# Two-layer mixer with GLA, retention, LRU and Hyena long convolution

A Trainium2 kernel in Tile, and a series of changes to it. Each change is traced through the code, then its result is given.

The kernel runs a two-layer network over 9 tiles of 128 tokens, 8 of the sample and 1 of the prompt. `phase0` builds the Hyena filters and the normalised, modulated, transposed input; `phase1` runs the gated-linear-attention and retention heads; `phase2` projects them and adds the gated residual; `phase3` runs the LRU and Hyena blocks; `phase4` projects again and finishes the output. Many matmul operands are split into a high and a low F32R part and multiplied as three products that accumulate in PSUM, which VectorE and ScalarE then read. Intermediates pass between phases through DRAM tiles such as `h_dram`, `y_dram`, `row_dram` and `x_dram`. Semaphores follow from the tracked reads and writes of each tile, while `issue_after`, `high_priority` and manual edges only shape the issue order.

## The inputs

The reference program's inputs, by name, type and shape:

~~~text
x_prompt: float32 [1, 128, 1024]
x_sample: float32 [1, 1024, 1024]
c: float32 [1, 1024]
state_gla: float32 [1, 1, 2, 4, 128, 256]
state_ret: float32 [1, 1, 2, 4, 128, 256]
state_lru: float32 [1, 1, 2, 1024]
c_ctx: float32 [1024]
norm_g: float32 [2, 1024]
w_mod: float32 [2, 1024, 3072]
b_mod: float32 [2, 3072]
ab_w_in: float32 [1, 1024, 6176]
ab_gate_w2: float32 [1, 2, 16, 512]
ab_gate_b: float32 [1, 2, 512]
ab_head_g: float32 [1, 2048]
ab_w_out: float32 [1, 2048, 1024]
cd_w_in: float32 [1, 1024, 6144]
hy_short_w: float32 [1, 3, 3072]
hy_short_b: float32 [1, 3072]
hy_w1: float32 [1, 33, 64]
hy_b1: float32 [1, 64]
hy_freq1: float32 [1, 64]
hy_w2: float32 [1, 64, 64]
hy_b2: float32 [1, 64]
hy_freq2: float32 [1, 64]
hy_w3: float32 [1, 64, 4096]
hy_b3: float32 [1, 4096]
hy_skip: float32 [1, 2, 1024]
lru_conv_w: float32 [1, 4, 1024]
lru_conv_b: float32 [1, 1024]
lru_w_r: float32 [1, 2, 8, 128, 128]
lru_b_r: float32 [1, 2, 1024]
lru_w_i: float32 [1, 2, 8, 128, 128]
lru_b_i: float32 [1, 2, 1024]
lru_lambda: float32 [1, 2, 1024]
cd_w_out: float32 [1, 2048, 1024]
final_g: float32 [1024]
~~~

## The kernel

This version passes the check below. Parts that the changes do not touch are left out, as marked.

~~~python
import math
from contextlib import ExitStack
import numpy as np
import concourse.bass as bass
import concourse.tile as tile
from concourse import mybir
F32 = mybir.dt.float32
F32R = mybir.dt.float32r
I32 = mybir.dt.int32
AF = mybir.ActivationFunctionType
OP = mybir.AluOpType
PSUM = bass.MemoryType.PSUM
DRAM = bass.MemoryType.DRAM
P = 128
D = 1024
KT = D // P
EARLY = 3
SEQ = 128
DEC = 1024
NT = 9
TOK = NT * P
CH = 384
EPS = 1e-6
DK = 128
DV = 256
NH = 4
PAD = 1159
CW = 1156
PO = 1027
# ... lines 30 to 32 left out
RMAGIC = 12582912.0
# ... lines 34 to 36 left out
FSIGN = {1: -1, 2: -1, 3: 1, 4: -1, 5: -1, 6: 1, 7: 1}
ISIGN = {1: 1, 2: -1, 3: -1, 4: -1, 5: 1, 6: 1, 7: -1}
LEAF = {1: 0, 3: 2, 5: 4, 7: 6, 2: 10, 4: 12, 6: 14}
COLS = {}
# ... lines 41 to 51 left out
def constants():
# ... lines 53 to 97 left out
    def feats(L):
        t = np.linspace(0.0, 1.0, L, dtype=np.float32)
        f = np.linspace(1e-4, 15, 16, dtype=np.float32)
        ang = (np.float32(2.0 * math.pi / L) * np.arange(L, dtype=np.float32))[:, None] * f[None]
        return t, np.concatenate([t[:, None], np.cos(ang), -np.sin(ang)], axis=-1).astype(np.float32)
# ... lines 103 to 134 left out
    out = {
# ... lines 136 to 140 left out
        "k_delta": np.tile(deltas[None], (P, 1)),
# ... lines 142 to 147 left out
class Step:
    def __init__(self, tc, i, o):
# ... lines 150 to 152 left out
        dr = self.st.enter_context(tc.tile_pool(name="dr", bufs=1, space=DRAM))
        self.h_dram = dr.tile([2, KT, P, 20 * P], F32, name="h_dram")
        self.y_dram = dr.tile([TOK, 2 * D], F32, name="y_dram")
        self.x_dram = dr.tile([TOK, D], F32, name="x_dram")
        self.yT_dram = dr.tile([16, P, TOK], F32, name="yT_dram")
        self.row_dram = dr.tile([2, P, CH], F32, name="row_dram")
        self.h1_dram = dr.tile([3, P, KT, CH], F32, name="h1_dram")
        self.pc = self.st.enter_context(tc.tile_pool(name="pc", bufs=1, side="left"))
# ... lines 161 to 163 left out
    def pool(self, st, name, bufs=1, side="left", space=None):
        kw = {"space": space} if space else {"side": side}
        return st.enter_context(self.tc.tile_pool(name=name, bufs=bufs, **kw))
    def t(self, pool, shape, tag, dt=F32, bufs=None):
        self.uid += 1
        kw = {"bufs": bufs} if bufs else {}
        return pool.tile(shape, dt, name=f"{tag}_{self.uid}", tag=tag, **kw)
    def act(self, out, in_, f, scale=1.0, bias=0.0, **kw):
        return self.nc.scalar.activation(out, in_, f, bias=bias, scale=scale, **kw)
    def tt(self, out, a, b, op):
        return self.nc.vector.tensor_tensor(out=out, in0=a, in1=b, op=op)
    def ts(self, out, a, s1, op0, s2=None, op1=None):
        if op1 is None:
            return self.nc.vector.tensor_scalar(out=out, in0=a, scalar1=s1, scalar2=None, op0=op0)
        return self.nc.vector.tensor_scalar(out=out, in0=a, scalar1=s1, scalar2=s2, op0=op0, op1=op1)
    def stt(self, out, a, s, op0, b, op1):
        return self.nc.vector.scalar_tensor_tensor(out=out, in0=a, scalar=s, in1=b, op0=op0, op1=op1)
    def mm(self, out, l, r, start=True, stop=True):
        self.last_mm = self.nc.tensor.matmul(out, l, r, start=start, stop=stop)
        return self.last_mm
    def tr(self, out, in_):
        return self.nc.tensor.transpose(out, in_, self.ident)
    def ld(self, out, in_):
        return self.nc.sync.dma_start(out, in_)
    def sto(self, out, in_):
        return self.nc.sync.dma_start(out, in_)
    def sto2(self, out, in_):
        return self.nc.gpsimd.dma_start(out, in_)
    def col(self, name, j=0, n=1):
        a = COLS[name][0] + j
        return self.cols[:, a:a + n]
    def rstd(self, pool, ms, shape, tag, scale=1.0):
        w = self.t(pool, [shape[0], 3, shape[1]], tag + "w")
        v, r, q = (w[:, k] for k in range(3))
# ... lines 198 to 205 left out
    def setup(self, po):
        i, pc = self.i, self.pc
        self.cond = po.tile([P, KT, 32], F32, name="cond")
        self.nc.gpsimd.memset(self.cond, 0.0)
        self.cols = pc.tile([P, 240], F32, name="cols")
        self.modA = pc.tile([P, 2, 2, KT], F32, name="modA")
        self.modB = pc.tile([P, 2, 2, KT], F32, name="modB")
        with ExitStack() as st:
            p = self.pool(st, "su", side="right")
            ps = self.pool(st, "sups", space=PSUM)
            sc = p.tile([16, P], F32, name="sc")
# ... lines 217 to 220 left out
            c = p.tile([P, 16], F32, name="cc")
            self.nc.vector.tensor_copy(c, pt[:, :16])
            l = [p.tile([P, 16], F32, name=f"cl{k}") for k in range(2)]
# ... lines 224 to 248 left out
    def silu_sig(self, a, l, x):
        self.act(a, x, AF.Abs)
        self.act(a, a, AF.Exp, scale=-1.0)
        self.act(l, a, AF.Ln, bias=1.0)
        self.stt(a, x, 0.0, OP.min, l, OP.subtract)
        self.act(a, a, AF.Exp)
    def modulation(self, layer, p, psm, pw, more=None):
        i = self.i
        acc = self.t(psm, [P, 2, 512], "mod")
        row = self.t(p, [P, 2, CH], "rows")
        bias = [None]
        def load_bias(src, tag):
            b_ = bias[0] = self.t(src, [P, 2, CH], tag)
            self.nc.gpsimd.memset(b_, 0.0)
# ... lines 263 to 272 left out
        def load():
            k, j = todo[len(ws)]
            src, tag, bufs = (more, "wm", 6) if more and len(ws) % 10 < 6 else (pw, "wr", 4)
            w = self.t(src, [P, n * CH], tag, bufs=bufs)
            self.nc.gpsimd.dma_start(w, i["w_mod"][layer, k * P:(k + 1) * P, j * CH:(j + n) * CH])
            ws.append(w)
# ... lines 279 to 291 left out
        for b in range(2):
            self.tt(row[:, b], acc[:, b, :CH], bias[0][:, b], OP.add)
            if b:
                self.sto(self.row_dram[layer], row[:, b])
        mt = self.t(p, [P, 18, 2], "modT")
        for b, n in ((0, 4), (1, 2)):
            pt = acc[:, b, :96 * n].rearrange("p (j c) -> p j c", j=3)
            for q in range(3):
                self.nc.tensor.transpose(pt[:, q], row[:32 * n, b, q * P:(q + 1) * P], self.ident[:32 * n, :32 * n])
            self.nc.vector.tensor_copy(
                mt[:, 12 * b:12 * b + 3 * n, :].rearrange("p (g j) r -> p j g r", j=3),
                pt.rearrange("p j (g r) -> p j g r", g=n)[:, :, :, 0:2])
        for r in range(2):
            self.nc.vector.tensor_copy(self.modB[:, layer, r], mt[:, 0:8, r])
            self.stt(self.modA[:, layer, r], mt[:, 8:16, r], 1.0, OP.add, self.col("norm_g", 8 * layer, 8), OP.mult)
    def gate_row(self, layer, r, p, ps, tag="po", gate=None):
        row = self.t(p, [P, CH], "row")
        self.ld(row, self.row_dram[layer])
        gate = self.t(*gate or (p, [P, D], "gate"))
        sel = self.t(self.pw, [P, D], "wl")[:, :4 * P].rearrange("p (g c) -> p g c", g=4)
        self.nc.gpsimd.memset(sel, 0.0)
        for g in range(1, 4):
            self.nc.vector.tensor_copy(sel[:, g], self.ident[:, 32 * g + r:32 * g + r + 1].to_broadcast([P, P]))
        for g in range(1, 4):
            pg = self.t(ps, [P, 512], tag)
            self.mm(pg[:, :CH], sel[:, g], row)
            s = CH * (4 + g)
            lo = max(s, 2 * D)
            self.nc.scalar.copy(gate[:, lo - 2 * D:s + CH - 2 * D], pg[:, lo - s:CH])
        return gate
    def norm_tile(self, p, x, junk, out, tag="n"):
        ss = self.t(p, [P, 1], tag + "ss")
        self.act(junk, x, AF.Square, accum_out=ss)
        r = self.rstd(p, ss, [P, 1], tag, 1.0 / D)
        if out is None:
            self.act(x, x, AF.Copy, scale=r)
        else:
            self.ts(out, x, r, OP.mult)
    def mod_transpose(self, ps, layer, t, xn, dst):
        r = 1 if t == NT - 1 else 0
        for half in range(2):
            pt = self.t(ps, [P, 512], "tr")
            for q in range(4):
                k = 4 * half + q
                self.tr(pt[:, q * P:(q + 1) * P], xn[:, k * P:(k + 1) * P])
            for q in range(4):
                k = 4 * half + q
                self.act(dst[:, k, :], pt[:, q * P:(q + 1) * P], AF.Identity, scale=self.modA[:, layer, r, k:k + 1],
                         bias=self.modB[:, layer, r, k:k + 1])
    def split(self, hi, lo, x):
        self.nc.scalar.copy(hi, x)
        self.tt(lo, x, hi.bitcast(F32), OP.subtract)
    def fold(self, p, v, out, tag):
        k = self.t(p, v.shape, tag)
        self.ts(k, v, 1.0 / (2 * math.pi), OP.mult, RMAGIC, OP.add)
        self.ts(k, k, RMAGIC, OP.subtract)
        self.stt(v, k, -PI2A, OP.mult, v, OP.add)
        self.stt(v, k, -PI2B, OP.mult, v, OP.add)
        self.ts(v, v, 3.1415925, OP.min, -3.1415925, OP.max)
        self.sins.append(self.act(out, v, AF.Sin))
    def table(self, name, after):
        ins = self.nc.scalar.preload_act_table_set(name)
        for a in after:
            self.tc.add_manual_dep(
                ins.ins, a.ins.name,
                mybir.DependencyInfo(mybir.DependencyClass.NoSync, mybir.DependencyReason.DATA),
                reason="table")
        return ins
    def mlp_loads(self, pt):
# ... lines 361 to 365 left out
        self.ident = self.pc.tile([P, P], F32, name="ident")
# ... lines 367 to 376 left out
    def filter_mlp(self, p, pt, ps, loads):
# ... lines 378 to 384 left out
        GA = self.t(p, [P, 2 * n + P], "GA", F32R)
        GB = self.t(p, [P, 2 * n + P], "GB", F32R)
# ... lines 387 to 389 left out
        hc = self.t(pt, [P, 4], "hc")
        self.nc.vector.tensor_copy(hc, pv[:, :4])
        for q in (0, 2):
            self.tt(hc[:, q:q + 1], hc[:, q:q + 1], hc[:, q + 1:q + 2], OP.mult)
        def parts(dst, src):
            self.nc.scalar.copy(GA[:, dst], src)
            self.nc.scalar.copy(GB[:64, dst], src[:64])
            self.tt(GA[64:, dst], src[64:], GA[64:, dst].bitcast(F32), OP.subtract)
        g1 = self.t(pt, [P, 2 * m], "g1")
        self.nc.gpsimd.memset(g2[:, n:], 0.0)
        for c in range(2):
            s = slice(c * m, (c + 1) * m)
            pm = self.t(ps, [P, 512], "tr")
            for e in range(2):
                self.mm(pm[64 * e:64 * e + 64, :m], w1, ft[:, (2 * e + c) * m:(2 * e + c + 1) * m])
            v = self.t(pt, [P, m], "sv", bufs=2)
            self.act(v, pm[:, :m], AF.Identity, scale=hc[:, 1:2], bias=hc[:, 0:1])
            self.fold(pt, v, g1[:, s], "sk")
        for e in range(2):
            h = slice(64 * e, 64 * e + 64)
            for c in range(2):
                pm = self.t(ps, [P, 512], "tr")
                self.mm(pm[:, :m], w2[h].rearrange("p a c -> p (a c)"), g1[h, c * m:(c + 1) * m])
                v = self.t(pt, [P, m], "sv", bufs=2)
                self.act(v, pm[:, :m], AF.Identity, scale=hc[:, 3:4], bias=hc[:, 2:3])
                lo, hi = (2 * e + c) * m, (2 * e + c + 1) * m
                self.fold(pt, v, g2[:, lo:hi], "sk")
                if lo == 0:
                    self.nc.vector.tensor_copy(g2[:, n:n + 1], g2[:, 0:1])
                    parts(slice(DEC, n + DEC + 1, n), g2[:, n + 1:n + 3])
                    parts(slice(2 * n, 2 * n + P), g2[:, n:])
                for z, (a, b) in enumerate(((lo, min(hi, DEC)), (DEC, hi))):
                    if a >= b:
                        continue
                    at = DEC * z
                    parts(slice(a + at, b + at), g2[:, a:b])
                    L, a = (SEQ, max(a, DEC + 1)) if z else (DEC, max(a, 1))
                    at = 2 * L + 1 + 3 * DEC * z
                    parts(slice(at - b, at - a), g2[:, a:b][:, ::-1])
        with self.tc.issue_after(self.late.ins):
            self.nc.gpsimd.dma_start(GB[64:], i["k_ones"])
        return GA, GB
    def butterfly(self, p, L, x, C):
        self.butterfly_even(p, L[1], x, C)
        self.butterfly_odd(p, L[0], x, C)
    def butterfly_even(self, p, E, xe, C):
        tt, stt = self.tt, self.stt
        A, S, M = OP.add, OP.subtract, OP.mult
        s4 = self.t(p, [P, 4, C], "bs")
        d4 = self.t(p, [P, 4, C], "bd")
        tt(s4, xe[:, 0:4], xe[:, 4:8], A)
        tt(d4, xe[:, 0:4], xe[:, 4:8], S)
        tt(E[:, 0:2], s4[:, 0:2], s4[:, 2:4], A)
        tt(E[:, 4:6], s4[:, 0:2], s4[:, 2:4], S)
        mp = self.t(p, [P, 2, C], "bu")
        tt(mp[:, 0], d4[:, 1], d4[:, 3], S)
        tt(mp[:, 1], d4[:, 1], d4[:, 3], A)
        stt(E[:, 2:4], mp, R2, M, d4[:, 0:4:2], A)
        stt(E[:, 6:8], mp, -R2, M, d4[:, 0:4:2], A)
    def butterfly_odd(self, p, L, xo, C):
        tt, stt = self.tt, self.stt
        A, S, M = OP.add, OP.subtract, OP.mult
# ... lines 452 to 473 left out
    def leaf(self, out_r, out_i, L, k):
        fw = self.fw
        L, E = L
# ... lines 477 to 491 left out
    def windows(self, pt, g):
        C = 256
        if g == 0:
            self.negt = pt.tile([P, 18], F32, name="negt")
            self.ld(self.negt, self.i["k_negt"])
        self.delta = self.t(pt, [P, C], "delta")
        self.ld(self.delta, self.i["k_delta"][:, g * C:(g + 1) * C])
        self.win = self.t(pt, [P, 18, C], "win")
        if g:
            self.window(0, 18)
    def window(self, a, b):
        for q in range(a, b):
            self.act(self.win[:, q], self.delta, AF.Exp, scale=self.negt[:, q:q + 1])
    def filter_weights(self, pt, n, g, o):
        i = self.i
        C = 256
        if n == 0:
            self.raw2 = pt.tile([P, 2, C], F32, name="raw2")
            self.nc.gpsimd.memset(self.raw2[64:], 0.0)
        elif o == 0:
            self.windows(pt, g)
# ... lines 513 to 531 left out
    def filters(self, p, pi, pt, G, ps, w, others, first, rest, work):
        C = 256
# ... lines 534 to 546 left out
        def leaves(n, g, o, ks, E, L, prompt):
            for k in ks:
# ... lines 549 to 562 left out
                H = self.t(p, [P, 2, 3, P], "fH", bufs=3)
# ... lines 564 to 572 left out
        for n, (g, o) in enumerate(todo):
            E = self.t(pi, [P, 8, C], "fd")
            L = a[:, 0:8]
# ... lines 576 to 592 left out
        for z in rest:
            pass
    def h_store(self, o, g, slot, src):
        n = src.shape[2]
        for b in range(2):
            self.sto(self.h_dram[o, 2 * g + b][:, slot * P:(slot + n) * P].rearrange("p (a c) -> p a c", c=P), src[:, b])
    def load_fw(self, pool):
        self.fw = pool.tile([P, 29, P], F32, name=f"fw_{self.uid}")
        self.ld(self.fw, self.i["k_fw"])
        self.uid += 1
    def phase0(self):
        self.hT = [[None] * 3 for n in "hl"]
        self.hst = ExitStack()
        with ExitStack() as st:
# ... lines 607 to 623 left out
            with self.tc.high_priority(200), self.tc.issue_after(self.last_ld.ins):
                G = self.filter_mlp(pt, pa, pst, loads)
            with self.tc.issue_after(self.last_mm.ins):
                self.vectors(pa, pst)
                with self.tc.issue_after(self.late.ins):
                    first = self.modulation(0, po, psm, pw, pa)
                    for z in range(16):
                        next(first)
            ctx = self.st.enter_context(self.tc.issue_after(self.table("natural_log_exp_and_others", self.sins).ins))
            self.window(0, 18)
            work, xs, tmps = [], {}, {}
            def h_tiles(c):
                ph = self.pool(self.hst, f"ph{c}")
                for z, n in enumerate("hl"):
                    self.hT[z][c] = ph.tile([P, KT, CH], F32R, name=f"h{n}{c}")
                for q in range(3):
                    t = 3 * c + q
                    s = slice(q * P, (q + 1) * P)
                    hi, lo = (x[c][:, :, s] for x in self.hT)
                    def load(t):
                        xs[t] = self.t(po, [P, D], "x0", bufs=2)
                        self.ld(xs[t], self.x_src(t))
                    def norm(t=t, q=q):
                        if not q:
                            load(t)
                        if q < 2:
                            load(t + 1)
                        tmp = self.t(po, [P, KT, P], "htmp")
                        self.norm_tile(po, xs[t], tmp.rearrange("p k c -> p (k c)"), None, "xn")
                        tmps[t] = tmp
                    def move(hi=hi, lo=lo, t=t):
                        self.mod_transpose(pst, 0, t, xs[t], tmps[t])
                        self.split(hi, lo, tmps[t])
                    work.extend((norm, move))
            def last():
                ptst.close()
                h_tiles(2)
# ... lines 661 to 664 left out
        self.pr = self.pool(self.prst, "pr", bufs=3, side="right")
    def x_src(self, t):
        return self.i["x_prompt"][0] if t == NT - 1 else self.i["x_sample"][0, t * P:(t + 1) * P]
    def wload(self, p, src, n, width=256, tag="w", bufs=2):
        hi = self.t(p, [P, KT, width], tag + "h", F32R, bufs=bufs)[:, :, :n]
        lo = self.t(p, [P, KT, width], tag + "l", F32R, bufs=bufs)[:, :, :n]
        for e in range(0, n, P):
            m = min(P, n - e)
            w = self.t(self.pr, [P, KT, P], "wr")[:, :, :m]
            self.w_loaded = self.ld(w, src[:, e:e + m].rearrange("(k p) e -> p k e", p=P))
            self.split(hi[:, :, e:e + m], lo[:, :, e:e + m], w)
        return hi, lo
# ... lines 677 to 683 left out
    def proj_et(self, ps, w, e0, ne, evac, chunks=range(3)):
        for c in chunks:
            pm = self.t(ps, [P, 512], "pp")
            self.mm3(pm[:ne, :CH], lambda x, k: w[x][:, k, e0:e0 + ne], lambda y, k: self.hT[y][c][:, k, :])
            evac(c, pm[:ne, :CH])
    def phase1(self):
        i = self.i
        with ExitStack() as st:
# ... lines 692 to 699 left out
            self.k_rk = self.pa.tile([P, NH, 2], F32, name="c_k_rk")
            self.ld(self.k_rk, i["k_rk"])
            pg = self.pg
            for name, dt in (("k_diag", F32), ("k_mask", I32)):
                tile_ = pg.tile([P, P], dt, name="c_" + name)
                self.ld(tile_, i[name])
                setattr(self, name, tile_)
            one = pg.tile([P, 1], F32, name="one")
            self.nc.gpsimd.memset(one, 1.0)
            self.ones = one.to_broadcast([P, P])
            self.negb = pg.tile([P, 8], F32, name="negb")
# ... lines 711 to 717 left out
            self.ga = pg.tile([96, TOK], F32R, name="ga")
            def evac(c, pm):
                o = self.ga[:, c * CH:(c + 1) * CH]
                self.nc.scalar.copy(o, pm)
                self.tt(o[32:64], pm[32:64], o[32:64].bitcast(F32), OP.subtract)
# ... lines 723 to 725 left out
    def head(self, h):
# ... lines 727 to 736 left out
        if gla:
            logs = self.gate_logs(hh)
        for dst, c0, sc in ((q, qc, DK ** -0.5 if gla else 1.0), (k, kc, 1.0 if gla else DK ** -0.5)):
            w = self.wload(self.pw, win[:, c0:c0 + DK], DK)
            def evac(c, pm):
                with self.tc.high_priority(200):
                    self.act(dst[:, 3 * c:3 * c + 3, :].rearrange("p t c -> p (t c)"), pm, AF.Copy, scale=sc)
            self.proj_et(self.pp, w, 0, DK, evac)
        if gla:
            qk, scal = self.gates(logs, q, k)
        else:
            qk, scal = self.decays(hh, q, k), None
        wv = self.wload(self.pw, win[:, vc:vc + DV], DV)
        v = [None] * NT
        states, ahead, step, final = self.sweeps(h, qk, scal, v)
        behind = []
        for t in (7, 6, 5, 4, 3, 2, 1, 0, 8):
            ks = [ahead(t, d) for d in range(2) if d or t == NT - 1]
            v[t] = self.t(pa, [P, 2, DV], "v", F32R, bufs=9)
            self.split(v[t][:, 0], v[t][:, 1], self.proj_te(wv, t))
            for x in behind:
                x()
            behind = [lambda t=t, ks=ks: step(t, 1, ks[0]) if t < NT - 1 else final(ks)]
        wz = self.wload(self.pw, win[:, zc:zc + DV], DV)
        kt = ahead(0, 0)
        for t in range(NT):
            kt2 = ahead(t + 1, 0) if t + 1 < NT - 1 else None
            part = self.scores(h, t, qk)
            pm = self.proj_te(wz, t)
            for x in behind:
                x()
            behind = []
            z = self.t(self.py, [P, DV], "sz", bufs=3)
            y = self.t(self.py, [P, DV], "y")
            self.silu_sig(z, y, pm)
            self.tt(z, z, pm, OP.mult)
            if t < NT - 1:
                step(t, 0, kt)
            kt = kt2
            self.outputs(h, t, qk, v, states, z, part, y)
    def proj_te(self, w, t):
        c, s = t // 3, slice((t % 3) * P, (t % 3 + 1) * P)
        pm = self.t(self.pp, [P, 512], "pp")[:, :DV]
        self.mm3(pm, lambda x, k: self.hT[x][c][:, k, s], lambda y, k: w[y][:, k, :])
        return pm
# ... lines 782 to 834 left out
    def decays(self, hh, q, k):
        pa = self.pa
        rq = self.t(self.pg, [P, NT, P], "cs", bufs=2)[:, :2]
        self.ld(rq, self.i["k_rq"][:, hh])
        rd = self.t(self.pg, [P, CH], "ge", bufs=2)[:, :P]
        self.ld(rd, self.i["k_rd"][:, hh])
        res = []
        for d, tag in ((0, "q0"), (1, "q1")):
            qd = self.t(pa, [P, NT, P], tag)
            self.tt(qd, q, rq[:, d].unsqueeze(1).to_broadcast([P, NT, P]), OP.mult)
            res.append((qd, k))
        return res + [q, rd]
    def sweeps(self, h, qk, scal, v):
        pa, i = self.pa, self.i
        gla = scal is not None
        hh = h % NH
        LAST = NT - 1
        def ahead(t, d):
            if t == (0 if d else LAST - 1):
                return
            pm = self.t(self.pkv, [P, 512], "kv")
            pt, pm = pm[:, :P], pm[:, DV:]
            self.tr(pt, qk[d][1][:, t, :])
            kt = self.t(pa, [P, 2, P], "kt", F32R, bufs=2)
            if gla:
                self.split(kt[:, 0], kt[:, 1], pt)
            else:
                r = self.k_rk[:, hh, d:d + 1]
                self.act(kt[:, 0], pt, AF.Copy, scale=r)
                self.stt(kt[:, 1], pt, r, OP.mult, kt[:, 0].bitcast(F32), OP.subtract)
            return pm, kt
        def kv(t, ks):
            pm, kt = ks
            self.mm3(pm, lambda x, k: kt[:, x], lambda y, k: v[t][:, y], 1)
            return pm
        src = i["state_gla" if gla else "state_ret"][0, 0]
        dst = self.o["new_state_gla" if gla else "new_state_ret"][0, 0]
        bufs = (3, 8)
        S = []
        for d in range(2):
            s = self.t(pa, [P, DV], f"S{d}" if gla else f"s{d}", bufs=1 if gla else bufs[d])
            self.ld(s, src[d, hh])
            S.append(s)
        states = [[None] * NT for d in range(2)]
        def step(t, d, ks):
            if gla:
                x = states[d][t] = self.t(pa, [P, DV], f"s{d}", bufs=bufs[d])
                self.ts(x, S[d], scal[d][:, 0, t:t + 1], OP.mult)
            else:
                states[d][t] = S[d]
            if ks is None:
                return
            pm = kv(t, ks)
            new = S[d] if gla else self.t(pa, [P, DV], f"s{d}", bufs=bufs[d])
            if gla:
                x = self.t(pa, [P, DV], "kvs", bufs=2)
                self.act(x, pm, AF.Identity, scale=scal[d][:, 2, t:t + 1])
                self.stt(new, S[d], scal[d][:, 1, t:t + 1], OP.mult, x, OP.add)
            else:
                self.stt(new, S[d], self.gamma[d, hh], OP.mult, pm, OP.add)
            S[d] = new
        def final(ks):
            for d in range(2):
                pm = kv(LAST, ks[d])
                x = self.t(pa, [P, DV], "kvs", bufs=2)
                if gla:
                    self.act(x, pm, AF.Identity, scale=scal[d][:, 2, LAST:LAST + 1])
                else:
                    self.nc.scalar.copy(x, pm)
                self.sto(dst[d, hh], x)
        return states, ahead, step, final
    def scores(self, h, t, qk):
        gla = h < NH
        psc = self.t(self.psc, [P, 512], "sc")
        parts = self.t(self.pa, [P, 2, P], "att", F32R, bufs=2)
        att = self.t(self.pa, [P, P], "atf", bufs=2)
        if gla:
            for d in range(2):
                self.mm(psc[:, d * P:(d + 1) * P], qk[d][1][:, t, :], qk[d][0][:, t, :])
            self.tt(att, psc[:, P:2 * P], self.k_diag, OP.mult)
            self.nc.vector.copy_predicated(att, self.k_mask, psc[:, 0:P])
        else:
            self.mm(psc[:, :P], qk[0][1][:, t, :], qk[2][:, t, :])
            self.tt(att, psc[:, :P], qk[3], OP.mult)
        self.split(parts[:, 0], parts[:, 1], att)
        return parts
    def outputs(self, h, t, qk, v, states, sz, parts, y):
        gla = h < NH
        LAST = NT - 1
# ... lines 924 to 931 left out
    def head_out(self, po, sz, y, center):
# ... lines 933 to 943 left out
        if center:
            self.ts(y, po, mv[:, 0:1], OP.subtract, r, OP.mult)
            self.tt(y, y, sz, OP.mult)
        else:
            self.stt(y, po, r, OP.mult, sz, OP.mult)
    def wout(self, p, src, gain, order):
        res = {}
        for k in order:
            w = self.t(self.pr, [P, D], "wr")
            self.ld(w, src[k * P:(k + 1) * P])
            hi = p[k].tile([P, D], F32R, name=f"woh{self.uid}_{k}")
            lo = p[k].tile([P, D], F32R, name=f"wol{self.uid}_{k}")
            if gain is None:
                self.split(hi, lo, w)
            else:
                g = self.col(gain, k)
                self.act(hi, w, AF.Copy, scale=g)
                self.stt(lo, w, g, OP.mult, hi.bitcast(F32), OP.subtract)
            res[k] = (hi, lo)
        self.uid += 1
        return res
    def lhs(self, y, k, a):
        x = y[k // 4][a]
        return x[k % 4] if isinstance(x, list) else x[:, k % 4, :]
    def half(self, po, y, w, order, h):
        pm = self.t(po, [P, 512], "po")
        for n, k in enumerate(order):
            for m, (a, b) in enumerate(((0, 0), (0, 1), (1, 0))):
                self.mm(pm, self.lhs(y, k, a), w[k][b][:, h * 512:(h + 1) * 512], n + m == 0, n == 15 and m == 2)
        return pm
    def products(self, po, y, w, order, between=None, at=(0, 16), pm=None):
        pm = pm or [self.t(po, [P, 512], "po") for h in range(2)]
        for n, k in list(enumerate(order))[at[0]:at[1]]:
            for h in range(2):
                s = slice(h * 512, (h + 1) * 512)
                for m, (a, b) in enumerate(((0, 0), (0, 1), (1, 0))):
                    self.mm(pm[h], self.lhs(y, k, a), w[k][b][:, s], n + m == 0, n == 15 and m == 2)
            if between and n % 4 == 3:
                between(n // 4)
        return pm
    def add(self, p, tag, pm, gate, x):
        for h in range(len(pm)):
            s = slice(h * 512, (h + 1) * 512)
            o = self.t(p, [P, 512], tag)
            self.tt(o, pm[h], gate[:, s], OP.mult)
            self.last_add = self.tt(x[:, s], x[:, s], o, OP.add)
    def quarter(self, p, bufs=5):
        return [self.t(p, [P, 4, P], "yt" + n, F32R, bufs=bufs) for n in "hl"]
    def phase2(self):
        i = self.i
        self.pw = self.pool(self.prst, "p3w", bufs=2, side="right")
        with ExitStack() as st:
            p = self.pool(st, "p2", side="right")
            wst = ExitStack()
            pw = {k: self.pool(wst, f"p2w{k}", side="left" if k < 13 else "right") for k in range(16)}
            py = self.pool(wst, "p2y")
            pt = self.pool(st, "p2t", bufs=2, space=PSUM)
            po = [self.pool(st, f"p2o{e}", bufs=2, space=PSUM) for e in range(2)]
            ps = self.pool(st, "p2u", bufs=2, space=PSUM)
            w = self.wout(pw, i["ab_w_out"][0], "ab_head_g", range(16))
            gate = self.gate_row(0, 0, p, ps, "tr")
            def after(t, x):
                xn = self.t(self.pr, [P, D], "wr")
                self.norm_tile(p, x, xn, xn)
                tmp = self.t(self.pr, [P, KT, P], "wr")
                self.mod_transpose(ps, 1, t, xn, tmp)
                c, q = divmod(t, 3)
                self.sto2(self.h1_dram[c][:, :, q * P:(q + 1) * P], tmp)
            yts = [[None] * 4 for t in range(NT)]
            def prep(t, q):
                y = self.t(py, [P, 512], "y", bufs=3)
                self.ld(y, self.y_dram[t * P:(t + 1) * P, q * 512:(q + 1) * 512])
                pm = self.t(pt, [P, 512], "tr")
                for e in range(4):
                    self.tr(pm[:, e * P:(e + 1) * P], y[:, e * P:(e + 1) * P])
                yts[t][q] = self.quarter(py)
                with self.tc.high_priority(100 if t == 0 else 0):
                    self.split(*(a.rearrange("p a c -> p (a c)") for a in yts[t][q]), pm)
            xs = []
            def between(t):
                def f(n):
                    if n == 1 and t:
                        after(t - 1, xs[t - 1])
                    if t < NT - 1:
                        prep(t + 1, n)
                return f
            for q in range(4):
                prep(0, q)
            for t in range(NT):
                last = t == NT - 1
                x = self.t(p, [P, D], "x", bufs=2)
                xs.append(x)
                self.ld(x, self.x_src(t))
                if last:
                    gate = self.gate_row(0, 1, p, ps, "tr")
                    self.first = [self.w128(b) for b in (0, KT)]
                if last:
                    for h in range(2):
                        s = slice(h * 512, (h + 1) * 512)
                        self.add(p, "og", [self.half(po[1], yts[t], w, range(16), h)], gate[:, s], x[:, s])
                        if h == 0:
                            after(t - 1, xs[t - 1])
                else:
                    pm = self.products(po[t % 2], yts[t], w, range(16), between(t))
                    self.add(p, "og", pm, gate, x)
                self.sto2(self.x_dram[t * P:(t + 1) * P], x)
            wst.close()
            self.hst = ExitStack()
# ... lines 1052 to 1062 left out
        def prep(t, q):
            n = 3 if q == 3 else 4
            y = self.t(py, [P, 512], "y", bufs=2).rearrange("p (a c) -> p a c", c=P)[:, :n]
            self.ld(y, self.yT_dram[4 * q:4 * q + n, :, t * P:(t + 1) * P].rearrange("k p t -> p k t"))
            yt = [x[:, :n] for x in self.quarter(pq, 6)]
            self.split(*yt, y)
            yts[t][q] = [[x[:, e] for e in range(n)] for x in yt]
            if q == 3:
                for x, z in zip(yts[t][q], self.z[1]):
                    x.append(z[:, t * P:(t + 1) * P])
# ... lines 1073 to 1078 left out
    def phase4_weights(self, a, b):
        self.p4w.update({k: self.pool(self.st4, f"p4w{k}") for k in range(a, b) if k not in self.p4w})
        self.w4.update(self.wout(self.p4w, self.i["cd_w_out"][0], None, range(a, b)))
    def phase4(self):
        i = self.i
        order = list(range(16))
        with self.st4 as st:
            p = self.pool(st, "p4")
            pl, yts, prep, w = self.p4w, self.yts, self.prep4, self.w4
            for k in order[9:]:
                pl[k] = self.pool(st, f"p4w{k}", side="right")
            po = [self.pool(st, f"p4o{e}", bufs=2, space=PSUM) for e in range(EARLY)]
            self.table("natural_log_exp_and_others", self.lru_acts[-5:])
            fg = self.t(self.pw, [P, D], "wh")
            self.ld(fg, i["final_g"].unsqueeze(0).to_broadcast([P, D]))
            pg = self.pool(st, "p4g", space=PSUM)
            pms = [None] * NT
            for t in range(EARLY):
                pms[t] = self.products(po[t], yts[t], w, order, at=(0, 8))
            for t in range(EARLY):
                prep(t, 2)
                self.products(po[t], yts[t], w, order, at=(8, 9), pm=pms[t])
            gate = self.gate_row(1, 0, self.py, pg, gate=(self.pw, [P, D], "wh"))
            w.update(self.wout(pl, i["cd_w_out"][0], None, order[9:]))
            prep(0, 3)
            def between(t):
                def f(n):
                    if t < EARLY - 1:
                        if n == 2:
                            prep(t + 1, 3)
                    elif t == EARLY - 1:
                        prep(t + 1, 2 * n - 4)
                        prep(t + 1, 2 * n - 3)
                    elif t < NT - 1:
                        prep(t + 1, n)
                return f
            for t in range(NT):
                x = self.t(p, [P, D], "x", bufs=2)
                self.ld(x, self.x_dram[t * P:(t + 1) * P])
                if t == NT - 1:
                    gate = self.gate_row(1, 1, self.py, pg, gate=(self.pr, [P, D], "wr"))
                ss = self.t(p, [P, 2], "ss")
                junk = self.t(self.pw, [P, D], "wl")
                if t < NT - 1:
                    pm = self.products(po[t % EARLY], yts[t], w, order, between(t), (9 if t < EARLY else 0, 16), pms[t])
                    self.add(self.pw, "wl", pm, gate, x)
                    self.act(junk, x, AF.Square, accum_out=ss[:, 0:1])
                else:
                    for h in range(2):
                        s = slice(h * 512, (h + 1) * 512)
                        self.add(self.pw, "wl", [self.half(po[t % EARLY], yts[t], w, order, h)], gate[:, s], x[:, s])
                        self.act(junk[:, s], x[:, s], AF.Square, accum_out=ss[:, h:h + 1])
                    self.tt(ss[:, 0:1], ss[:, 0:1], ss[:, 1:2], OP.add)
# ... lines 1132 to 1149 left out
    def short_conv(self, out, raw, name, blk, width, left):
        at = 2 - left
        taps = [self.col(name + "_w", KT * k * (3 if width == 3 else 1) + blk) for k in range(width)]
        self.act(out, raw[:, at:at + CW], AF.Identity, scale=taps[0], bias=self.col(name + "_b", blk))
        for k in range(1, width):
            self.stt(out, raw[:, at + k:at + k + CW], taps[k], OP.mult, out, OP.add)
    def raws(self, p, n):
        self.raw = []
        for k in range(n):
            r = p.tile([P, PAD], F32, name=f"raw{k}")
# ... lines 1160 to 1163 left out
    def next_raw(self):
        self.nraw += 1
        return self.raw[self.nraw % len(self.raw)]
    def w128(self, blk):
        return self.wload(self.pw, self.i["cd_w_in"][0][:, blk * P:(blk + 1) * P], P, P)
    def load_h(self, c):
        ph = self.pool(self.hst, f"p3c{c}")
        for z, n in enumerate("hl"):
            self.hT[z][c] = ph.tile([P, KT, CH], F32R, name=f"g{n}{c}")
# ... lines 1173 to 1176 left out
    def phase3(self):
        self.load_h(2)
        with ExitStack() as st:
# ... lines 1180 to 1182 left out
            with ExitStack() as s2:
# ... lines 1184 to 1188 left out
                self.z = self.z, [self.pool(self.st4, "p4z" + n).tile([P, TOK], F32R, name="z" + n) for n in "hl"]
# ... lines 1190 to 1192 left out
    def lru_rates(self, p):
        n = 16
        pc = self.pc
        self.kap = pc.tile([P, n], F32, name="kap")
        self.hkap = pc.tile([P, n], F32, name="hkap")
        self.hbr = pc.tile([P, n], F32, name="hbr")
        self.hbi = pc.tile([P, n], F32, name="hbi")
        self.last = pc.tile([P, n], F32, name="last")
        self.tiny = pc.tile([P, 1], F32, name="tiny")
# ... lines 1202 to 1221 left out
    def early(self, evac):
        def f(c, pm):
            with self.tc.high_priority(0):
                evac(c, pm)
        return f
    def gate_z(self, p, out):
        def f(c, pm):
            o = out[:, c * CH:(c + 1) * CH]
            self.lru_acts.append(self.act(o, pm, AF.Tanh, scale=0.5))
            self.stt(o, o, 1.0, OP.add, pm, OP.mult)
        return f
    def halves(self, out, a, s, b):
        self.stt(out[:, :DEC], a[:, :DEC], s, OP.mult, b[:, :DEC], OP.mult)
        self.stt(out[:, DEC:TOK], a[:, PO:PO + SEQ], s, OP.mult, b[:, DEC:TOK], OP.mult)
    def lru(self, p, st):
# ... lines 1237 to 1253 left out
        def parts(xc, wg):
            wh, wl = [self.t(pl, [P, 2, 2, P], "w" + n, F32R) for n in "hl"]
            self.split(wh, wl, wg)
            xh, xl = [self.t(p, [P, CW], f"L{d}", F32R) for d in range(2)]
            for lo, hi in pieces:
                self.split(xh[:, lo:hi], xl[:, lo:hi], xc[:, lo:hi])
            return xc, wh, wl, xh, xl
        def outputs(b):
            z = self.t(p, [P, 9, P], ("xt", "cy")[b % 2]).rearrange("p a c -> p (a c)")
            w = self.w128(40 + b)
            for ps, c in ((self.ps, (0, 1)), (pz, (2,))):
                self.proj_et(ps, w, 0, P, self.early(self.gate_z(p, z)), c)
            return z
        def gates(b, xc, wh, wl, xh, xl):
            q = p if b % 2 else pe
            aa = [self.t(q, [P, CW], f"H{d}") for d in range(2)]
# ... lines 1270 to 1323 left out
    def lru_last(self, p, ps):
        pt = self.t(ps, [P, 512], "po")[:16, :P]
        self.tr(pt, self.last)
        ls = self.t(p, [16, P], "ls")
        self.nc.vector.tensor_copy(ls, pt)
        self.sto(self.o["new_state_lru"][0, 0].rearrange("d (b p) -> (d b) p", p=P), ls)
    def hyena(self, p):
        i = self.i
        with ExitStack() as st:
# ... lines 1333 to 1336 left out
            for b in range(KT):
# ... lines 1338 to 1343 left out
                for s in range(3):
                    r = raw[s] if s < 2 else self.next_raw()
                    if b or s == 2:
                        w = self.w128(KT * s + b)
                        if b == 0:
                            with self.tc.issue_after(self.w_loaded.ins):
                                self.load_fw(ph)
                                self.iv = ph.tile([P, 27, P], F32, name="iv")
# ... lines 1352 to 1356 left out
                v, x1, x2 = u
                def gate(c, pm):
                    z = self.t(ph, [P, CH], "P2")
                    self.act(z, pm, AF.Tanh, scale=0.5)
# ... lines 1361 to 1370 left out
    def times(self, y, x):
        a = y.rearrange("p a c -> p (a c)")
        self.tt(a[:, :DEC], a[:, :DEC], x[:, :DEC], OP.mult)
        self.tt(a[:, DEC:], a[:, DEC:], x[:, PO:PO + SEQ], OP.mult)
    def wide(self, p, tag, n=8):
        return self.t(p, [P, max(CW, n * P)], tag)[:, :n * P].rearrange("p (a c) -> p a c", c=P)
    def long_conv(self, p, o, b, src):
        tt, stt = self.tt, self.stt
        A, S, M = OP.add, OP.subtract, OP.mult
        H = [self.wide(p, f"H{e}", 10) for e in range(2)]
# ... lines 1381 to 1389 left out
        L = [x, self.wide(p, "L1")]
# ... lines 1391 to 1393 left out
        for ks in ((0, 8), (1, 2), (3, 4), (5, 6), (7,)):
            X = self.t(self.pX, [P, 2, 2, P], "X")
# ... lines 1396 to 1415 left out
            Y = self.t(p, [P, 2, 2, P], "Y")
            tt(Y[:, 0, :m], P1[:, :m, 0], P1[:, :m, 1], S)
            tt(Y[:, 1, :m], P2[:, :m, 0], P2[:, :m, 1], A)
            def finish(ks=ks, Y=Y):
                pd = self.t(self.pD, [P, 512], "pd")
                for e, k in enumerate(ks):
# ... lines 1422 to 1450 left out
        E = y
# ... lines 1452 to 1478 left out
_INS = ['x_prompt', 'x_sample', 'c', 'state_gla', 'state_ret', 'state_lru', 'c_ctx', 'norm_g', 'w_mod', 'b_mod',
# ... lines 1480 to 1482 left out
_OUTS = [('y_prompt', (1, SEQ, D)), ('y_sample', (1, DEC, D)), ('new_state_gla', (1, 1, 2, NH, DK, DV)),
# ... lines 1484 to 1493 left out
def kernel(**inputs):
# ... lines 1495 to 1500 left out
    for name, a in data.items():
        arrays[f"in_{name}_dram"] = a
        i[name] = nc.dram_tensor(f"in_{name}_dram", a.shape, mybir.dt.from_np(a.dtype), kind="ExternalInput").ap()
    for name, shape in _OUTS:
        o[name] = nc.dram_tensor(f"out_{name}_dram", shape, F32, kind="ExternalOutput").ap()
# ... lines 1506 to 1510 left out
~~~

## The check

Each version is built for the chip and then run in the instruction-level simulator with its race detector on. The run must end, and the outputs must be finite and agree with the reference within bounds. A version can fail by a data race (a PSUM bank conflict among them), a semaphore race, a deadlock, NaN or inf, wrong values, a read of memory that it has not written, or a refusal by the build. The simulator fills memory that was never written with NaN and refuses most reads of bytes that still belong to an earlier tile. Tile gives a tile its slot at its first write; tiles of one tag take their slots in the order in which the code first writes them, while other ready work may be reordered; a deadlock over slots is found when the kernel is built.

## Change 1, to the kernel above

~~~diff
--- before.py
+++ after.py
@@ -630,7 +630,7 @@
                     for z in range(16):
                         next(first)
             ctx = self.st.enter_context(self.tc.issue_after(self.table("natural_log_exp_and_others", self.sins).ins))
-            self.window(0, 18)
+            self.window(6, 18)
             work, xs, tmps = [], {}, {}
             def h_tiles(c):
                 ph = self.pool(self.hst, f"ph{c}")
~~~

The call in `phase0` that fills the first group's `self.win` now covers slices 6 to 17 instead of 0 to 17. Two things are to be checked: whether every slice of `self.win` that the first group's filters read is written beforehand, and whether the call in `windows` for later groups writes all 18 slices of the tile it allocates.

`windows` allocates `self.win` as `[P, 18, C]` with `C = 256` and calls `self.window(0, 18)` only under `if g:`. For group 0 it loads `self.negt` and `self.delta` and writes no slice, so the filling rests on the call in `phase0`. `window(a, b)` issues one `Exp` activation for each `q in range(a, b)`, and `range(6, 18)` gives 12 of them, for slices 6 to 17. Slices 0 to 5, which are 6 × 256 = 1536 columns on every partition, get no write.

For a later group, `filter_weights` reaches `self.windows(pt, g)` with `g` nonzero, and `self.window(0, 18)` writes all 18 slices. That place holds, but it serves a newly allocated tile and fills nothing for group 0.

The loop `for n, (g, o) in enumerate(todo)` takes group 0 through the same filter code as the others, which is built on 18 slices. Its read of slices 0 to 5 of `self.win` has no write to wait for and meets memory that was never written. On a chip, leftover bytes would scale the filter there.

Verdict: it reads memory that it has not written, or goes out of bounds.

Result: the version read memory that it had not written, or went out of bounds.

~~~text
RuntimeError: Attempt to read data for sbuf tensor win_7_140 (id: 21) accessed memory that's uninitialized
~~~

## Change 2, to the kernel above

~~~diff
--- before.py
+++ after.py
@@ -403,7 +403,7 @@
             for e in range(2):
                 self.mm(pm[64 * e:64 * e + 64, :m], w1, ft[:, (2 * e + c) * m:(2 * e + c + 1) * m])
             v = self.t(pt, [P, m], "sv", bufs=2)
-            self.act(v, pm[:, :m], AF.Identity, scale=hc[:, 1:2], bias=hc[:, 0:1])
+            self.ts(v, pm[:, :m], hc[:, 1:2], OP.mult, hc[:, 0:1], OP.add)
             self.fold(pt, v, g1[:, s], "sk")
         for e in range(2):
             h = slice(64 * e, 64 * e + 64)
@@ -411,7 +411,7 @@
                 pm = self.t(ps, [P, 512], "tr")
                 self.mm(pm[:, :m], w2[h].rearrange("p a c -> p (a c)"), g1[h, c * m:(c + 1) * m])
                 v = self.t(pt, [P, m], "sv", bufs=2)
-                self.act(v, pm[:, :m], AF.Identity, scale=hc[:, 3:4], bias=hc[:, 2:3])
+                self.ts(v, pm[:, :m], hc[:, 3:4], OP.mult, hc[:, 2:3], OP.add)
                 lo, hi = (2 * e + c) * m, (2 * e + c + 1) * m
                 self.fold(pt, v, g2[:, lo:hi], "sk")
                 if lo == 0:
@@ -426,8 +426,7 @@
                     L, a = (SEQ, max(a, DEC + 1)) if z else (DEC, max(a, 1))
                     at = 2 * L + 1 + 3 * DEC * z
                     parts(slice(at - b, at - a), g2[:, a:b][:, ::-1])
-        with self.tc.issue_after(self.late.ins):
-            self.nc.gpsimd.dma_start(GB[64:], i["k_ones"])
+        self.nc.gpsimd.dma_start(GB[64:], i["k_ones"])
         return GA, GB
     def butterfly(self, p, L, x, C):
         self.butterfly_even(p, L[1], x, C)
~~~

In `filter_mlp`, two scale-and-bias steps move from ScalarE activations to VectorE `tensor_scalar`, and the `k_ones` DMA loses its `issue_after(self.late.ins)`. Two things are to be checked: whether `v` reaches `fold` with the same scale and bias applied, within the bounds, and whether the DMA into `GB[64:]` needs no edge from `self.late` to build and to land before `GB` is read.

The activation computed `hc[:, 1:2]` times `pm` plus `hc[:, 0:1]`. The new `self.ts` passes the same two columns in the same order, `OP.mult` first and `OP.add` second; the second step does so with columns 3 and 2. `hc` is F32, so both pointer scalars share a dtype, and `pm` is the only tensor input. The Trainium skill, page "PSUM — Partial Sum Buffer", allows VectorE one tensor input from PSUM and does not count pointer scalars. VectorE computes in fp32 and `v` is F32, so at most the product gets a rounding of its own before `fold`, which rounds in fp32 at each of its own steps.

The `k_ones` DMA reads an input that the kernel only reads and writes `GB[64:]`, while `parts` writes `GB[:64, dst]`. The halves share no partition, so neither overwrites the other. `issue_after` adds a NoSync edge that shapes issue order and carries no data. The tracked write of `GB[64:]` still makes each later reader of `GB` wait for the DMA's semaphore, and removing an edge closes no cycle.

Verdict: it passes the check.

Result: the version passed the check.

## Change 3, to the kernel above

~~~diff
--- before.py
+++ after.py
@@ -304,20 +304,12 @@
         for r in range(2):
             self.nc.vector.tensor_copy(self.modB[:, layer, r], mt[:, 0:8, r])
             self.stt(self.modA[:, layer, r], mt[:, 8:16, r], 1.0, OP.add, self.col("norm_g", 8 * layer, 8), OP.mult)
-    def gate_row(self, layer, r, p, ps, tag="po", gate=None):
-        row = self.t(p, [P, CH], "row")
-        self.ld(row, self.row_dram[layer])
-        gate = self.t(*gate or (p, [P, D], "gate"))
-        sel = self.t(self.pw, [P, D], "wl")[:, :4 * P].rearrange("p (g c) -> p g c", g=4)
-        self.nc.gpsimd.memset(sel, 0.0)
+    def gate_row(self, layer, r, gate, ld):
         for g in range(1, 4):
-            self.nc.vector.tensor_copy(sel[:, g], self.ident[:, 32 * g + r:32 * g + r + 1].to_broadcast([P, P]))
-        for g in range(1, 4):
-            pg = self.t(ps, [P, 512], tag)
-            self.mm(pg[:, :CH], sel[:, g], row)
             s = CH * (4 + g)
             lo = max(s, 2 * D)
-            self.nc.scalar.copy(gate[:, lo - 2 * D:s + CH - 2 * D], pg[:, lo - s:CH])
+            ld(gate[:, lo - 2 * D:s + CH - 2 * D],
+               self.row_dram[layer, 32 * g + r:32 * g + r + 1, lo - s:].to_broadcast([P, s + CH - lo]))
         return gate
     def norm_tile(self, p, x, junk, out, tag="n"):
         ss = self.t(p, [P, 1], tag + "ss")
@@ -751,7 +743,7 @@
         states, ahead, step, final = self.sweeps(h, qk, scal, v)
         behind = []
         for t in (7, 6, 5, 4, 3, 2, 1, 0, 8):
-            ks = [ahead(t, d) for d in range(2) if d or t == NT - 1]
+            ks = [ahead(t, d) for d in (1, 0) if d or t == NT - 1]
             v[t] = self.t(pa, [P, 2, DV], "v", F32R, bufs=9)
             self.split(v[t][:, 0], v[t][:, 1], self.proj_te(wv, t))
             for x in behind:
@@ -759,9 +751,10 @@
             behind = [lambda t=t, ks=ks: step(t, 1, ks[0]) if t < NT - 1 else final(ks)]
         wz = self.wload(self.pw, win[:, zc:zc + DV], DV)
         kt = ahead(0, 0)
+        part2 = self.scores(h, 0, qk)
         for t in range(NT):
             kt2 = ahead(t + 1, 0) if t + 1 < NT - 1 else None
-            part = self.scores(h, t, qk)
+            part, part2 = part2, self.scores(h, t + 1, qk) if t + 1 < NT else None
             pm = self.proj_te(wz, t)
             for x in behind:
                 x()
@@ -849,6 +842,7 @@
         gla = scal is not None
         hh = h % NH
         LAST = NT - 1
+        kts, kept = {}, None if gla else [self.t(self.pg, [P, NT, P], n, F32R) for n in "qk"]
         def ahead(t, d):
             if t == (0 if d else LAST - 1):
                 return
@@ -950,7 +944,7 @@
         res = {}
         for k in order:
             w = self.t(self.pr, [P, D], "wr")
-            self.ld(w, src[k * P:(k + 1) * P])
+            self.last_w = self.ld(w, src[k * P:(k + 1) * P])
             hi = p[k].tile([P, D], F32R, name=f"woh{self.uid}_{k}")
             lo = p[k].tile([P, D], F32R, name=f"wol{self.uid}_{k}")
             if gain is None:
@@ -1001,7 +995,6 @@
             po = [self.pool(st, f"p2o{e}", bufs=2, space=PSUM) for e in range(2)]
             ps = self.pool(st, "p2u", bufs=2, space=PSUM)
             w = self.wout(pw, i["ab_w_out"][0], "ab_head_g", range(16))
-            gate = self.gate_row(0, 0, p, ps, "tr")
             def after(t, x):
                 xn = self.t(self.pr, [P, D], "wr")
                 self.norm_tile(p, x, xn, xn)
@@ -1029,13 +1022,18 @@
                 return f
             for q in range(4):
                 prep(0, q)
+            with self.tc.issue_after(self.last_w.ins):
+                gate = self.gate_row(0, 0, p.tile([P, D], F32, name="gate0"), self.ld)
             for t in range(NT):
                 last = t == NT - 1
                 x = self.t(p, [P, D], "x", bufs=2)
                 xs.append(x)
-                self.ld(x, self.x_src(t))
+                xs_ld = self.ld(x, self.x_src(t))
+                if t == 4:
+                    with self.tc.issue_after(xs_ld.ins):
+                        gate1 = self.gate_row(0, 1, p.tile([P, D], F32, name="gate1"), self.ld)
                 if last:
-                    gate = self.gate_row(0, 1, p, ps, "tr")
+                    gate = gate1
                     self.first = [self.w128(b) for b in (0, KT)]
                 if last:
                     for h in range(2):
@@ -1090,7 +1088,7 @@
             po = [self.pool(st, f"p4o{e}", bufs=2, space=PSUM) for e in range(EARLY)]
             self.table("natural_log_exp_and_others", self.lru_acts[-5:])
             fg = self.t(self.pw, [P, D], "wh")
-            self.ld(fg, i["final_g"].unsqueeze(0).to_broadcast([P, D]))
+            self.sto2(fg, i["final_g"].unsqueeze(0).to_broadcast([P, D]))
             pg = self.pool(st, "p4g", space=PSUM)
             pms = [None] * NT
             for t in range(EARLY):
@@ -1098,7 +1096,7 @@
             for t in range(EARLY):
                 prep(t, 2)
                 self.products(po[t], yts[t], w, order, at=(8, 9), pm=pms[t])
-            gate = self.gate_row(1, 0, self.py, pg, gate=(self.pw, [P, D], "wh"))
+            gate = self.gate_row(1, 0, self.t(self.pw, [P, D], "wh"), self.sto2)
             w.update(self.wout(pl, i["cd_w_out"][0], None, order[9:]))
             prep(0, 3)
             def between(t):
@@ -1116,7 +1114,7 @@
                 x = self.t(p, [P, D], "x", bufs=2)
                 self.ld(x, self.x_dram[t * P:(t + 1) * P])
                 if t == NT - 1:
-                    gate = self.gate_row(1, 1, self.py, pg, gate=(self.pr, [P, D], "wr"))
+                    gate = self.gate_row(1, 1, self.t(self.pr, [P, D], "wr"), self.sto2)
                 ss = self.t(p, [P, 2], "ss")
                 junk = self.t(self.pw, [P, D], "wl")
                 if t < NT - 1:
~~~

`gate_row` now loads broadcast rows from `row_dram` instead of using matmuls, `scores` runs one tile ahead, the `ahead` calls run in direction order 1, 0, and some loads move. Two things are to be checked: whether `gate_row` fills every column of `gate` from the right row of `row_dram`, and whether each `ks` entry that `step` and `final` use belongs to their direction.

`modulation` stores `row[:, 1]` to `self.row_dram[layer]`, a `[P, CH]` block with `CH = 384`. In `gate_row`, g = 1 gives s = 1920 and lo = 2048, so row 32 + r from column 128 fills `gate` columns 0 to 255. For g = 2, s = 2304 and row 64 + r fills 256 to 639. For g = 3, s = 2688 and row 96 + r fills 640 to 1023. The widths 256 + 384 + 384 make 1024, and the rows are those that the `ident` columns `32 * g + r` selected. This place holds.

`ks` is now built over `d in (1, 0)`. For t from 7 to 0 only d = 1 passes the filter, so `ks[0]` given to `step(t, 1, ks[0])` is direction 1. At t = 8 both pass, and the list is `[ahead(8, 1), ahead(8, 0)]`.

`final` loops `for d in range(2)` and calls `kv(LAST, ks[d])`, so `dst[0, hh]` receives direction 1's keys and `dst[1, hh]` direction 0's. Those keys differ through `qk[d][1]` in the GLA heads and through `self.k_rk[:, hh, d:d + 1]` in the retention heads. Both `new_state_gla` and `new_state_ret` come out wrong.

Verdict: it gives wrong values.

Result: the version gave wrong values.

~~~text
output 0 (1, 128, 1024): relative error 4.260e-06 (under 2e-2 is asked for); farthest at (0, 101, 253): -34.09623718261719 for -34.09666442871094
output 1 (1, 1024, 1024): relative error 5.843e-06 (under 2e-2 is asked for); farthest at (0, 333, 626): -11.384749412536621 for -11.385790824890137
output 2 (1, 1, 2, 4, 128, 256): relative error 1.872e+00 (under 2e-2 is asked for); farthest at (0, 0, 1, 0, 80, 153): 128.19476318359375 for 2.6354784965515137
output 3 (1, 1, 2, 4, 128, 256): relative error 2.987e-01 (under 2e-2 is asked for); farthest at (0, 0, 0, 0, 122, 253): -2.2969415187835693 for 0.5307185053825378
output 4 (1, 1, 2, 1024): relative error 2.793e-06 (under 2e-2 is asked for); farthest at (0, 0, 1, 202): -10.444601058959961 for -10.444629669189453
~~~
